# A change to a kernel

A Trainium2 kernel in raw Bass. Each change is traced through the code before it is run; then its result is given, and at the end why.

## The inputs

From the reference program:

~~~python
D_MODEL = 1024
BATCH = 1
SEQ = 256
DEPTH = 2
D_SSM = D_MODEL // 2
SSM_GROUP = 16
SSM_GROUPS = D_SSM // SSM_GROUP
SSM_STATE = 64
DT_MIN = 1e-3
DT_MAX = 1e-1
D_ATTN = D_MODEL - D_SSM
HEAD_DIM = 64
N_HEADS = D_ATTN // HEAD_DIM
MOBA_BLOCK = 256
MOBA_TOPK = 3
Q_CHUNK = 32
REL_BUCKETS = 32
REL_MAX_DIST = 128
CONV_WIDTH = 31
D_CONV = D_MODEL
FFN_HIDDEN = 2816
FFN_CONV_WIDTH = 3
N_EVEN = (DEPTH + 1) // 2
N_ODD = DEPTH // 2
EPS = 1e-6
_first_inputs = first_inputs
_narrow_inputs = first_inputs
GRID_W = 64
CTX_LEN = 256
N_MIXERS = 2
N_MLA = (DEPTH + 1) // 2
N_HYENA = DEPTH // 2
MLA_HEADS = 16
QK_NOPE = 64
QK_ROPE = 32
QK_DIM = QK_NOPE + QK_ROPE
V_HEAD = 64
Q_LORA = 512
KV_LORA = 256
ROPE_THETA = 10000.0
Q_BLOCK = 128
HY_BANDS = 16
HY_POS_DIM = 1 + 2 * HY_BANDS
HY_FILTER_HIDDEN = 64
HY_DECAY_SLOW = math.log(100.0) / 1.5
HY_DECAY_FAST = math.log(100.0) / 0.3
HY_FILTER_INIT = 0.02
D_FF = 2816
F32 = jnp.float32
_drawn_inputs = setup_inputs
def setup_inputs(seed=0):
    out = dict(first_inputs(seed))
    for name, value in second_inputs(seed + 1).items():
        if name != "x":
            out[name + "_2"] = value
    return out
def setup_inputs(seed=0):
    import zlib
    import numpy as np
    out = dict(_drawn_inputs(seed))
    spreads = {}
    factors = {'ctx_2': 8.0,
     'c_ctx_2': 8.0,
     'mod_b_2': 8.0,
     'norm_mix_g_2': 8.0,
     'norm_ffn_g_2': 22.964,
     'mla_w_dq_2': 8.0,
     'mla_g_q_2': 8.0,
     'mla_w_uq_2': 8.0,
     'mla_w_dkv_2': 6.514,
     'mla_g_kv_2': 8.0,
     'mla_w_uk_2': 8.0,
     'mla_w_uv_2': 6.418,
     'mla_w_o_2': 6.906,
     'hy_b_in_2': 8.0,
     'hy_conv_b_2': 8.0,
     'hy_f_b1_2': 4.041,
     'hy_f_freq1_2': 8.0,
     'hy_f_b2_2': 3.249,
     'hy_f_freq2_2': 8.0,
     'hy_decay_2': 4.539,
     'hy_b_out_2': 64.0,
     'ffn_conv_b_2': 61.019}
    for name, (base, spread) in spreads.items():
        noise = np.random.default_rng([zlib.crc32(name.encode()), seed]).standard_normal(out[name].shape)
        drawn = base * np.exp(spread * noise) if base else spread * noise
        out[name] = jnp.asarray(drawn.astype(out[name].dtype))
    for name, factor in factors.items():
        out[name] = (out[name] * factor).astype(out[name].dtype)
    return out
~~~

## The kernel

This version passes the check below. Parts that the changes do not touch are left out, as marked.

~~~python
import math
from contextlib import ExitStack
import numpy as np
import concourse.bass as bass
from concourse import mybir
F32 = mybir.dt.float32
F32R = mybir.dt.float32r
BF16 = mybir.dt.bfloat16
ALU = mybir.AluOpType
ACT = mybir.ActivationFunctionType
AX_X = mybir.AxisListType.X
P = 128
T = 256
D = 1024
DT = D // P
F = 2816
FT = F // P
EPS = 1e-6
CHUNK = 2048
SLOTS = 3
SSM_G, SSM_H, SSM_P = 32, 16, 64
ST = SSM_G * SSM_P // P
UT = SSM_G * SSM_H // P
HEADS, HD = 8, 64
TAPS = 31
PE_TAPS = 8
MH = 16
NOPE, ROPE, VH = 64, 32, 64
QL, KVL = 512, 256
KEYS = 2 * T
HY_HID = 64
MASKED = -1.0e30
# ... lines 33 to 39 left out
COL, _n = {}, 0
for _name, _rows in PAR:
    COL[_name] = _n
    _n += _rows
PAR_ROWS = _n
MOD_COLS = 384
# ... lines 46 to 52 stand in the diff
    t = np.arange(T)
    ident = np.eye(P, dtype=np.float32)
    half = ROPE // 2
# ... lines 56 to 89 left out
def tiled(w):
    return w.reshape(-1, P, w.shape[-1]).transpose(1, 0, 2)
# ... lines 92 to 98 left out
def weight_chunks(w):
# ... lines 100 to 105 left out
    for name, n in STREAM:
# ... lines 107 to 111 left out
        for c in range(n):
# ... lines 113 to 124 left out
            else:
                key = {"ab_in": "ab_w_in", "ab_out": "ab_w_out", "cm_out": "cm_w_out", "dq": "mla_w_dq_2", "mla_out": "mla_w_o_2",
                       "hy_out": "hy_w_out_2"}[name]
                yield columns_of(w[key][0], c, 256)
# ... lines 129 to 135 stand in the diff
    steps = np.repeat(w["ssm_log_dt"].reshape(ST, 2, 1), SSM_P, 2).reshape(ST, P)
    out["par"] = np.concatenate([steps if n == "log_dt" else w[n].reshape(-1, P) for n, _ in PAR]).T
    out["x_t"] = tiled(w["x"][0].T).reshape(P, -1)
# ... lines 139 to 141 left out
    bias = np.where(dist[:, :, None] >= 0, w["rel_bias"][bucket], np.float32(MASKED))
# ... lines 143 to 153 left out
class Count:
    def __init__(self, sem):
        self.sem, self.n = sem, 0
    def on(self, ins):
        ins.then_inc(self.sem, 1)
        self.n += 1
        return self.n
def build(nc, A, out):
    with ExitStack() as ctx:
# ... lines 163 to 165 left out
        def sem(name):
            if name not in names:
                names[name] = ctx.enter_context(nc.semaphore(name))
            return names[name]
        raw = [sb(f"raw{i}", [P, CHUNK]) for i in range(SLOTS)]
# ... lines 171 to 177 left out
        par = sb("par", [P, PAR_ROWS])
        mod = sb("mod", [P, 5, 48])
# ... lines 180 to 183 left out
        ones = sb("ones", [P, P])
        zeros = sb("zeros", [P, 512], BF16)
        eps = sb("eps", [P, 1])
        ARENA = 20992
        arena = sb("arena", [P, ARENA])
        def at(off, *shape):
            n = int(np.prod(shape))
            assert off + n <= ARENA, (off, shape)
            v = arena[:, off:off + n]
            if len(shape) == 2:
                v = v.rearrange("p (a b) -> p a b", a=shape[0])
            if len(shape) == 3:
                v = v.rearrange("p (a b c) -> p a b c", a=shape[0], b=shape[1])
            return v
        HALF = DT // 2 * MOD_COLS
        START_SLOTS = 3
        mod_acc = [at(START_SLOTS * HALF + i * 2 * MOD_COLS, 2, MOD_COLS) for i in range(3)]
        ffn0 = START_SLOTS * HALF + 3 * 2 * MOD_COLS
        gate_c, up_c, gate_s, act_f = (at(ffn0 + 512 * i, 2, T) for i in range(4))
        FREE = ffn0 + 4 * 512
        mod_w = [at((0 if i < START_SLOTS else FREE - START_SLOTS * HALF) + i * HALF, DT // 2, MOD_COLS) for i in range(MOD_SLOTS)]
        e_re, e_im = at(FREE, ST, T), at(FREE + ST * T, ST, T)
        TAIL = FREE + 2 * ST * T
# ... lines 207 to 214 stand in the diff
        back_a, back_b = (at(PREP + 3584 + 512 * i, 2, T) for i in range(2))
# ... lines 216 to 222 stand in the diff
        sig = at(FREE + DT * (T + TAPS - 1), 2, T)
        mean = at(FREE + DT * (T + TAPS - 1) + 512, T)
        diag = [at(ffn0 + i * P, P) for i in range(2 * PE_TAPS)]
        ctx_w = [at(i * DT * CTX_COLS, DT, CTX_COLS) for i in range(3)]
        v_mla = at(0, 2 * KEYS // T, D)
        mla_mod_w = [at(2 * KEYS // T * D + i * HALF, DT // 2, MOD_COLS) for i in range(MLA_MOD_SLOTS)]
        MLA_ACC = 2 * KEYS // T * D + MLA_MOD_SLOTS * HALF
        mla_mod_acc = [at(MLA_ACC + i * 2 * MOD_COLS, 2, MOD_COLS) for i in range(2)]
# ... lines 231 to 254 left out
        cols_ = sb("cols", [P, 23, 16])
# ... lines 256 to 266 left out
        bank = [ctx.enter_context(nc.psum_tensor(f"bank{i}", [P, 512], F32)) for i in range(8)]
        def half(b, e):
            return bank[b][:, e * T:(e + 1) * T]
        stream = []
        Q = {}
        def chunks(name, n):
            Q[name] = sum(k for _, k in stream)
            stream.append((name, n))
# ... lines 275 to 281 stand in the diff
        bank_free = sem("bank_free")
# ... lines 283 to 297 stand in the diff
                        ("hy_out", 4)):
            FILL[name] = _f
# ... lines 300 to 310 left out
        def norm_of(src, g, l=None, sh=0, kt=DT, width=D, parts=(h_hi, h_lo)):
# ... lines 312 to 318 left out
        for e in range(2):
            NORMS.append(norm_of(c_kv[:, :, e, :], column("mla_g_kv_2"), kt=KVL // P, width=KVL,
                                 parts=tuple(kv_part(v)[:, :, e, :] for v in (a_hi, a_lo))))
# ... lines 322 to 325 left out
        SQ, SCALED, H = [0], [0], [0]
# ... lines 327 to 331 left out
        PART = {"attention": [1, 2], "glu": [3, 4], "ssm": [5, 6], "mla_out": [7, 8, 9, 10], "hy_out": [11, 12, 13, 14]}
        HY_WINDOW, HY_TAPS, HY_FILTER, HY_TURN, HY_SPECTRUM = [0, 2], [1, 3], [5, 6], [6, 7, 8, 9], [8, 10]
        def tiles_of(v, p):
# ... lines 335 to 341 stand in the diff
                s = q % SLOTS
                more = 0 if i is None else 6 * i
                if q >= SLOTS:
                    sp.wait_ge(hi_done, q - SLOTS + 1 + more)
                    sp.wait_ge(lo_done, q - SLOTS + 1 + more)
                src = A["stream"][bass.ds(q + more, 1)].rearrange("o p n -> (o p) n")
                sp.dma_start(raw[s][:], src).then_inc(raw_landed[s], 16)
            def load_mod(m, i=None):
                more = 0 if i is None else 6 * i
                buf, landed, _, n = MOD_HALF[m]
                if m >= n:
                    sp.wait_ge(sem("mod_used"), m - n + 1 + more)
                src = A["mod_stream"][bass.ds(m + more, 1)].rearrange("o p (k n) -> (o p) k n", k=DT // 2)
                sp.dma_start(buf, src).then_inc(landed, 16)
            def load_ctx_mod(b):
                if b >= 3:
                    sp.wait_ge(sem("ctx_mod_done"), b - 2)
                sp.dma_start(ctx_w[b % 3], A["ctx_mod"][b].rearrange("p (k n) -> p k n", k=DT)).then_inc(sem(f"ctx_mod_landed{b % 3}"), 16)
            def load_plain(name, c0=0, c1=None):
                for c in range(c0, dict(stream)[name] if c1 is None else c1):
                    load(Q[name] + c)
            def load_ffn(f, b0):
# ... lines 364 to 366 left out
                with sp.Fori(0, 5) as i:
                    for e in range(2):
                        for j in range(3):
                            load(q + 2 + 3 * e + j, i)
                            if b0 is not None:
                                if e == j == 0:
                                    sp.wait_ge(sem("h_ready"), H[FFN_NORM[f] + 1])
                                load_mod(2 * b0 + 3 * e + j, i)
                load(q + 32)
# ... lines 376 to 402 stand in the diff
            load_plain("cm_in", 0, 5)
            sp.wait_ge(sem("mod_turned"), MB[1] + MOD_BLOCKS)
# ... lines 405 to 411 left out
                load_ctx_mod(b)
            load_plain("cm_out", 3)
            load_ffn(1, MB[3])
            for name in ("dq", "dkv"):
                load_plain(name)
                if name == "dq":
                    sp.wait_ge(sem("mod_used"), 2 * MB[4])
                    sp.dma_start(ctx_t, A["ctx_t"].rearrange("p (k t) -> p k t", k=DT)).then_inc(sem("ctx_landed"), 16)
                    for n, dst in (("rope_cos", rope_cos), ("rope_sin", rope_sin), ("turn", turn_w)):
                        sp.dma_start(dst, A[n]).then_inc(sem("rope_landed"), 16)
            for name in ("uq", "ukv", "mla_out"):
                load_plain(name)
            sp.wait_ge(sem("q_pe_ready"), 1)
# ... lines 425 to 427 left out
            sp.wait_ge(sem("mla_scores"), 2 * MH)
            sp.dma_start(pos, A["hy_z"]).then_inc(sem("hy_net_landed"), 16)
            sp.dma_start(hy_w[0], A["hy_f_w1_2"][0]).then_inc(sem("hy_net_landed"), 16)
# ... lines 431 to 444 left out
            for p in range(4):
                sp.wait_ge(sem("x_ready"), 20 + p + 1)
                sp.dma_start(out[:, 2 * p:2 * p + 2, :], tiles_of(x, p)).then_inc(sem("stored"), 16)
            sp.wait_ge(sem("stored"), 64)
        @block.gpsimd
        def _(pool):
# ... lines 451 to 478 stand in the diff
                    pool.wait_ge(sem("state_ready"), j)
                if j >= 2:
# ... lines 481 to 485 left out
                nc.gpsimd.tensor_tensor(s_[:, 1, :], back_a[:, 1, :], back_b[:, 0, :], ALU.add).then_inc(sem("state_ready"), 1)
            pool.wait_ge(sem("h_ready"), H[8])
# ... lines 488 to 490 left out
        def _(act):
# ... lines 492 to 498 left out
            def hi_upto(q):
                while nxt[0] <= min(q, NQ - 1):
                    hi(nxt[0])
                    nxt[0] += 1
            def square(n, p):
                nc.scalar.activation(tiles_of(sq, p), tiles_of(NORMS[n]["src"], p), ACT.Square).then_inc(sem("sq_ready"), 1)
            def norm_std(n):
                act.wait_ge(sem("norm_sum"), n + 1)
                if n:
                    act.wait_ge(sem("rstd_ready"), n)
                nc.scalar.activation(std[:], bank[7][:, 0:T], ACT.Sqrt, bias=eps[:, 0:1], scale=1.0 / NORMS[n]["width"])\
                    .then_inc(sem("std_ready"), 1)
            def norm_upper(n):
                v = NORMS[n]
                for p in range(v["kt"] // 2):
                    act.wait_ge(sem("scaled"), SCALED[n] + p + 1)
                    for k in range(2 * p, 2 * p + 2):
                        if v["l"] is None:
                            ins = nc.scalar.activation(v["parts"][0][:, k, :], hf[:, k, :], ACT.Copy)
                        else:
                            ins = nc.scalar.activation(v["parts"][0][:, k, :], hf[:, k, :], ACT.Identity,
                                                       bias=mod[:, v["l"], v["sh"] + k:v["sh"] + k + 1])
                    ins.then_inc(sem("upper_ready"), 1)
# ... lines 522 to 529 left out
            def projection_norm(name, n):
                for c in range(4):
                    if c < 3:
                        hi_upto(Q[name] + c + 3)
                    act.wait_ge(bank_free, FILL[name] + c + 1)
# ... lines 535 to 538 left out
            act.dma_start(par[:], A["par"]).then_inc(sem("par_landed"), 16)
            act.dma_start(x[:], A["x_t"].rearrange("p (k t) -> p k t", k=DT)).then_inc(sem("x_landed"), 16)
            act.dma_start(c_raw, A["ssm_c"].rearrange("p (e j c) -> p e j c", e=2, j=ST)).then_inc(sem("c_landed"), 16)
            act.dma_start(b_turned, A["ssm_b"].rearrange("p (e t s) -> p e t s", e=2, t=UT)).then_inc(sem("b_landed"), 16)
# ... lines 543 to 559 stand in the diff
                src = bank[4 + (FILL["ab_in"] + c) % 2][:].rearrange("p (a b) -> p a b", a=2)
                if c < 6:
                    dst = (u_t, q_t, k_t)[c // 2][:, (c % 2) * 2:(c % 2) * 2 + 2, :]
# ... lines 563 to 574 stand in the diff
                    k = 4 * (h % 2) + qt
                    ins = nc.scalar.activation(s, s, ACT.Exp, bias=small[:, k:k + 1], accum_out=small[:, k + 2:k + 3])
                ins.then_inc(sem("exp_ready"), 1)
                act.wait_ge(sem("probs_turned"), h + 1)
                nc.scalar.activation(pT[h % 2], bank[6][:].rearrange("p (a b) -> p a b", a=2), ACT.Copy).then_inc(sem("probs_t"), 1)
                act.wait_ge(sem("head_done"), h + 1)
                r = 64 * (h % 2)
                nc.scalar.activation(q_t[r:r + 64, h // 2, :], bank[7][r:r + 64, 0:T], ACT.Copy).then_inc(sem("att_out"), 1)
            act.wait_ge(sem("att_out"), HEADS)
# ... lines 584 to 606 left out
            def ffn(f):
                last, two = f == LAST_FFN, f >= 2
# ... lines 609 to 611 left out
                def step(s, q, i=None):
                    more = 0 if i is None else 6 * i
                    steps = done + s
                    act.wait_ge(chunk_done, q + 1 + more)
                    for e in range(2):
                        ins = nc.scalar.activation(gate_c[:, e, :], half(4, e), ACT.Identity,
                                                   scale=par[:, bass.ds(wb[center] + 2 * s + e, 1)],
                                                   bias=par[:, bass.ds(bb + 2 * s + e, 1)])
# ... lines 620 to 845 left out
        def _(dve):
            chain = Count(sem("dve_chain"))
            def link(ins):
                dve.wait_ge(chain.sem, chain.on(ins))
            nxt = [0]
            def lo(q, i=None):
                s = q % SLOTS
                dve.wait_ge(hi_done, q + 1 + (0 if i is None else 6 * i))
                nc.vector.tensor_tensor(w_lo[s][:], raw[s][:], w_hi[s][:].bitcast(F32), ALU.subtract).then_inc(lo_done, 1)
            def lo_upto(q):
                while nxt[0] <= min(q, NQ - 1):
                    lo(nxt[0])
# ... lines 858 to 863 stand in the diff
                ring = sums_of(b)
                acc = ring[b % len(ring)]
                if b >= len(ring):
                    dve.wait_ge(sem("mod_turned"), b - len(ring) + 1 + 3 * per)
                last = [None, None]
                for kt in range(DT):
                    kh, e = kt // 4, kt % 2
                    buf, landed, n, _ = MOD_HALF[2 * b + kh]
                    w = buf[:, kt % 4, :]
                    c = silu_c[:, c0 + kt:c0 + kt + 1]
                    if kt % 4 == 0:
                        dve.wait_ge(landed, n + 16 * per)
                    if kt < 2:
                        ins = nc.vector.tensor_scalar(acc[:, e, :], w, c, None, ALU.mult)
                    else:
                        if last[e] is None:
                            dve.wait_ge(sem("mod_used"), 2 * b + 1 + 6 * per)
                        else:
                            chain_wait(last[e])
                        ins = nc.vector.scalar_tensor_tensor(acc[:, e, :], w, c, acc[:, e, :], ALU.mult, ALU.add)
                    if kt == DT // 2 - 1 or kt == DT - 1 and not merge:
                        ins.then_inc(sem("mod_used"), 1)
                        last[e] = None
                    else:
                        last[e] = chain.on(ins)
                if merge:
                    chain_wait(last[1])
                    nc.vector.tensor_tensor(acc[:, 0, :], acc[:, 0, :], acc[:, 1, :], ALU.add).then_inc(sem("mod_used"), 1)
            more = [0]
            def chain_wait(n):
                dve.wait_ge(chain.sem, n + more[0])
            dt, dec, mag, th, k_, r_ = (cols_[:, i, :] for i in range(6))
            sn, cs = cols_[:, 8, :], cols_[:, 9, :]
# ... lines 897 to 902 left out
            def reduce_angle(dst, src, tmp):
# ... lines 904 to 913 left out
                pi = float(np.float32(3.1415925))
                return nc.vector.tensor_scalar(dst, dst, pi, -pi, ALU.min, ALU.max)
            link(reduce_angle(cols_[:, 6, :], th, k_))
            link(nc.vector.tensor_scalar(r_, cols_[:, 6, :], float(np.pi / 2), None, ALU.add))
# ... lines 918 to 927 stand in the diff
            link(nc.vector.tensor_tensor(n1, li, li, ALU.mult))
            link(nc.vector.tensor_tensor(den, n0, n1, ALU.add))
# ... lines 930 to 943 left out
            link(nc.vector.tensor_tensor(c_tmp[1], c_raw[:, 1], cib, ALU.mult))
            link(nc.vector.tensor_tensor(c_of[0], c_tmp[0], c_tmp[1], ALU.subtract))
# ... lines 946 to 961 stand in the diff
                dve.wait_ge(sem("rstd_ready"), n + 1)
            def norm(n):
                v = NORMS[n]
                if n:
                    dve.wait_ge(sem("h_ready"), H[n])
# ... lines 967 to 975 left out
                        ins = nc.vector.scalar_tensor_tensor(hf[:, k, :], v["src"][:, k, :], gain(k), rstd[:], ALU.mult, ALU.mult)
                    ins.then_inc(sem("scaled"), 1)
                def lower(p):
                    dve.wait_ge(sem("upper_ready"), SCALED[n] + p + 1)
                    for k in range(2 * p, 2 * p + 2):
                        up, low = v["parts"][0][:, k, :].bitcast(F32), v["parts"][1][:, k, :]
# ... lines 982 to 986 left out
                    ins.then_inc(sem("h_ready"), 1)
                scaled(0)
                for p in range(pairs):
                    if p + 1 < pairs:
# ... lines 991 to 1005 stand in the diff
                nc.vector.tensor_tensor(rot_a, bu, e_re[:, j, :].unsqueeze(1).broadcast_to([P, 2, T]), ALU.mult)
                nc.vector.tensor_tensor(rot_b, bu, e_im[:, j, :].unsqueeze(1).broadcast_to([P, 2, T]), ALU.mult).then_inc(sem("bu_used"), 1)
                dve.wait_ge(sem("bu_used"), j + 1)
                n0_ = chain.on(nc.vector.tensor_tensor(rot_w[:, 0, :], rot_a[:, 0, :], rot_b[:, 1, :], ALU.add))
                n1_ = chain.on(nc.vector.tensor_tensor(rot_w[:, 1, :], rot_a[:, 1, :], rot_b[:, 0, :], ALU.subtract))
                if j >= 2:
                    dve.wait_ge(sem("state_ready"), j - 1)
                for e, n in enumerate((n0_, n1_)):
                    chain_wait(n)
# ... lines 1015 to 1026 left out
            def head(h):
# ... lines 1028 to 1034 left out
                nc.vector.scalar_tensor_tensor(s, bank[3][:].rearrange("p (a b) -> p a b", a=2), HD ** -0.5,
                                               sq[:, 2 * (h % 4):2 * (h % 4) + 2, :], ALU.mult, ALU.add).then_inc(sem("scores_used"), 1)
                dve.wait_ge(sem("scores_used"), h + 1)
                nc.vector.tensor_reduce(small[:, k:k + 2], s, AX_X, ALU.max, negate=True).then_inc(sem("peak_ready"), 1)
                dve.wait_ge(sem("exp_ready"), h + 1)
                link(nc.vector.reciprocal(small[:, k + 2:k + 4], small[:, k + 2:k + 4]))
# ... lines 1041 to 1052 stand in the diff
            for p, n in enumerate(PART["attention"]):
                part_lower(n, tiles_of(h_lo, 2 + p), tiles_of(q_t, p), tiles_of(h_hi, 2 + p))
            for p, n in enumerate(PART["glu"]):
                part_lower(n, tiles_of(a_lo, p), tiles_of(y_ssm, p), tiles_of(a_hi, p))
            for p in range(2):
                dve.wait_ge(bank_free, FILL["glu"] + p + 1)
                nc.vector.tensor_tensor(tiles_of(u_t, p), tiles_of(u_t, p), tiles_of(y_ssm, p), ALU.mult).then_inc(sem("ssm_out"), 1)
# ... lines 1060 to 1082 left out
            def ffn(f, l, b0, c0):
                last, two = f == LAST_FFN, f >= 2
                q0, wb, wu, _, _ = ffn_columns(f)
                done = f * (FT // 2)
                def taps(dst, b, w, s):
                    n = [None, None]
                    shifts = ((0, 1), (2, -1)) if two else ((1, 1), (0, 2))
                    for k, (tap, d) in enumerate(shifts):
                        for e in range(2):
                            if k:
                                chain_wait(n[e])
                            o, src = (dst[:, e, d:], half(b, e)[:, 0:T - d]) if d > 0 else (dst[:, e, 0:T - 1], half(b, e)[:, 1:T])
# ... lines 1095 to 1234 left out
                nc.vector.tensor_tensor(tiles_of(h_lo, p), tiles_of(hf, p), tiles_of(h_hi, p).bitcast(F32), ALU.subtract).then_inc(sem("h_ready"), 1)
# ... lines 1236 to 1382 left out
        def _(pe):
# ... lines 1384 to 1392 left out
            def norm_sum(n):
                for p in range(NORMS[n]["kt"] // 2):
                    norm_pair(n, p)
            def mod_turn(b, column, i=None, parts=2):
                ring = sums_of(b)
                pe.wait_ge(sem("mod_used"), 2 * b + 2 + (0 if i is None else 6 * i))
                for n in range(3):
                    for e in range(parts):
                        ins = nc.tensor.matmul(bank[6][:, bass.ds(column + n, 1)], ring[b % len(ring)][:, e, n * P:(n + 1) * P], ones[:, 0:1],
# ... lines 1402 to 1414 stand in the diff
                    if c:
                        norm_pair(n, c - 1)
# ... lines 1417 to 1428 left out
            def feature_chunk(q, fill, kt, hh, hl, staged=None, order=None):
# ... lines 1430 to 1432 left out
                for n in range(tiles):
                    if n % 2 == 0 and fill + n // 2 >= 2:
                        pe.wait_ge(bank_free, fill + n // 2 - 1)
# ... lines 1436 to 1440 left out
                ins.then_inc(chunk_done, 1)
            def h_of(n):
# ... lines 1443 to 1455 stand in the diff
                pe.wait_ge(bank_free, fill - 1)
                for t in range(2):
                    for k in range(DT):
                        tok = slice(t * P, (t + 1) * P)
# ... lines 1460 to 1467 stand in the diff
                r = slice(32 * (j % 4), 32 * (j % 4) + 32)
                for e in range(2):
                    ins = nc.tensor.matmul(half(j % 3, e), b_turned[r, e, j // 4, :], u_t[r, j // 4, :], start=True, stop=True)
                ins.then_inc(sem("bu_ready"), 1)
            def y_of(j):
                pe.wait_ge(sem("state_ready"), j + 1)
                r = 32 * (j % 4)
                if j >= 8 and j % 4 == 0:
# ... lines 1476 to 1487 left out
            def head_out(h):
# ... lines 1489 to 1498 left out
                r = 64 * (h % 2)
                for kt in range(2):
                    ins = nc.tensor.matmul(bank[7][r:r + 64, 0:T], v_tok[:, kt, h * HD:(h + 1) * HD], hf[:, 4 + 2 * (h % 2) + kt, :],
                                           start=(kt == 0), stop=(kt == 1))
                ins.then_inc(sem("head_done"), 1)
            pe.wait_ge(bank_free, FILL["ab_in"] + 8)
            pe.wait_ge(sem("b_landed"), 16)
            pe.wait_ge(sem("c_ready"), 1)
            bu(0)
            bu(1)
            scores(0)
            for h in range(HEADS):
                if h + 1 < HEADS:
# ... lines 1512 to 1517 stand in the diff
            feature_chunk(Q["glu"], FILL["glu"], UT, a_hi, a_lo, part_of("glu"))
            projection("ab_out", 1, part_of("attention", "ssm"), [4, 5, 6, 7, 0, 1, 2, 3])
            def filter_layer(n):
                if n:
                    pe.wait_ge(sem("hy_hid"), 1)
# ... lines 1523 to 1525 left out
            def ffn(f, b0):
# ... lines 1527 to 1530 left out
                def up_gate(s, q, i=None, staged=None):
                    more = 0 if i is None else 6 * i
# ... lines 1533 to 1623 left out
            pe.wait_ge(sem("h_ready"), H[8])
# ... lines 1625 to 1649 left out
            pe.wait_ge(sem("h_ready"), H[11])
# ... lines 1651 to 1759 left out
    arrays, A = {}, {}
# ... lines 1761 to 1764 left out
        A[name] = nc.dram_tensor("in_" + name, a.shape, mybir.dt.from_np(a.dtype), kind="ExternalInput").ap()
# ... lines 1766 to 1769 left out
~~~

## The check

Each version is built for the chip and then run in the instruction-level simulator with its race detector on. The run must end, and the outputs must be finite and agree with the reference within bounds. A version can fail by a data race, a semaphore race, a deadlock, NaN or inf, wrong values, a read of memory that it has not written, or a refusal by the build. The simulator fills memory that was never written with NaN and refuses most reads of bytes that still belong to an earlier tile.

## Change 1, to the kernel above

~~~diff
--- before.py
+++ after.py
@@ -46,7 +46,10 @@
 MOD_BLOCKS = 6 * D // MOD_COLS
 MOD_SLOTS = 6
 MLA_MOD_SLOTS = 2
-FIRST_BLOCKS = 3 * D // MOD_COLS
+PM_COLS = 256
+PM_BLOCKS = 6 * D // PM_COLS
+PM_FIRST = 2 * D // PM_COLS
+PM_SLOTS, PM_LATE = 8, 6
 CTX_COLS = 256
 CTX_BLOCKS = 2 * D // CTX_COLS
 def consts():
@@ -129,7 +132,10 @@
 def laid_out(w):
     out = {}
     out["stream"] = np.stack([c.reshape(P, CHUNK) for c in weight_chunks(w)])
-    mods = [w["mod_w"][0], w["mod_w"][1], w["mod_w_2"][0], w["mod_w_2"][1]]
+    mods = [w["mod_w"][1], w["mod_w_2"][0], w["mod_w_2"][1]]
+    m = w["mod_w"][0]
+    out["mod_pe"] = np.stack([tiled(m[512 * kh:512 * kh + 512, PM_COLS * b:PM_COLS * b + PM_COLS]).reshape(P, -1)
+                              for b in range(PM_BLOCKS) for kh in range(2)])
     out["mod_stream"] = np.stack([tiled(m[512 * kh:512 * kh + 512, MOD_COLS * b:MOD_COLS * b + MOD_COLS]).reshape(P, -1)
                                   for m in mods for b in range(MOD_BLOCKS) for kh in range(2)])
     out["ctx_mod"] = np.stack([columns_of(w["mod_w_2"][0], b, CTX_COLS).reshape(P, -1) for b in range(CTX_BLOCKS)])
@@ -207,8 +213,13 @@
         u_t, q_t, k_t = (at(4 * T * i, UT, T) for i in range(3))
         v_tok = at(3 * 4 * T, 2, HEADS * HD)
         PREP = 4 * 4 * T
-        late_mod_w = [at(PREP + i * HALF, DT // 2, MOD_COLS) for i in range(MLA_MOD_SLOTS)]
-        late_mod_acc = [at(PREP + MLA_MOD_SLOTS * HALF + i * 2 * MOD_COLS, 2, MOD_COLS) for i in range(2)]
+        PM = DT // 2 * PM_COLS
+        pm_w = [at((0 if i < 4 else FREE - 4 * PM) + i * PM, DT // 2, PM_COLS) for i in range(PM_SLOTS)]
+        pm_late = [raw[i // 2][:, i % 2 * PM:(i % 2 + 1) * PM].rearrange("p (k n) -> p k n", k=DT // 2) for i in range(PM_LATE)]
+        e1, e2, pow_a, pow_b = (at(PREP + 512 * i, 2, ST, 16) for i in range(4))
+        pows = [at(PREP + 2048 + 2 * ST * i, 2, ST) for i in range(8)]
+        pow_sq = at(PREP + 2048 + 2 * ST * 8, 2, ST)
+        e_part = at(PREP + 2560, 2, 16, 16)
         rot_a, rot_b, rot_w = (at(PREP + 512 * i, 2, T) for i in range(3))
         z_buf = [at(PREP + 1536 + 512 * i, 2, T) for i in range(2)]
         s_buf = [at(PREP + 2560 + 512 * i, 2, T) for i in range(2)]
@@ -216,7 +227,8 @@
         b_turned = at(TAIL, 2, UT, P)
         c_turned = at(TAIL + 1024, 2, UT, P)
         y_ssm = at(TAIL + 2048, UT, T)
-        e_tmp = at(TAIL + 2048, ST * T // 4)
+        pm_acc = [at(PREP + 9 * 512, PM_COLS), at(TAIL + 3072, PM_COLS)]
+        silu_wide = at(TAIL + 3072 + PM_COLS, DT, 32)
         c_raw = hf[:, 0:4, :].rearrange("p (e a) (b c) -> p e (a b) c", e=2, c=32)
         c_tmp = [hf[:, 4 + 2 * i:6 + 2 * i, :].rearrange("p a (b c) -> p (a b) c", c=32) for i in range(2)]
         padded = at(FREE, DT, T + TAPS - 1)
@@ -275,7 +287,7 @@
         for _name, _count in STREAM:
             chunks(_name, _count)
         LAST_FFN = 3
-        MB = {0: 0, 1: MOD_BLOCKS, 3: 2 * MOD_BLOCKS, 4: 3 * MOD_BLOCKS}
+        MB = {1: 0, 3: MOD_BLOCKS, 4: 2 * MOD_BLOCKS}
         NQ = sum(k for _, k in stream)
         raw_landed = [sem(f"raw_landed{i}") for i in range(SLOTS)]
         hi_done, lo_done, chunk_done = sem("hi_done"), sem("lo_done"), sem("chunk_done")
@@ -283,15 +295,27 @@
         mod_landed = [sem(f"mod_landed{i}") for i in range(MOD_SLOTS)]
         mla_mod_landed = [sem(f"mla_mod_landed{i}") for i in range(MLA_MOD_SLOTS)]
         MOD_HALF, _n_ = [], {}
-        for m in range(2 * 4 * MOD_BLOCKS):
+        for m in range(2 * 3 * MOD_BLOCKS):
             j, stage = m % (2 * MOD_BLOCKS), m // (2 * MOD_BLOCKS)
-            late = stage == 0 and j >= 2 * FIRST_BLOCKS
-            n = MLA_MOD_SLOTS if late else (START_SLOTS, MOD_SLOTS, MOD_SLOTS, MLA_MOD_SLOTS)[stage]
-            two = late or stage == 3
-            buf, landed = ((late_mod_w if late else mla_mod_w, mla_mod_landed) if two else (mod_w, mod_landed))
+            two = stage == 2
+            n = MLA_MOD_SLOTS if two else MOD_SLOTS
+            buf, landed = (mla_mod_w, mla_mod_landed) if two else (mod_w, mod_landed)
             key = (two, j % n)
             _n_[key] = _n_.get(key, 0) + 16
             MOD_HALF.append((buf[j % n], landed[j % n], _n_[key], n))
+        pm_landed = [sem(f"pm_landed{i}") for i in range(PM_SLOTS)]
+        PM_PIECE, _n_ = [], [0] * PM_SLOTS
+        for m in range(2 * PM_BLOCKS):
+            k = m % PM_SLOTS if m < 2 * PM_FIRST else (m - 2 * PM_FIRST) % PM_LATE
+            _n_[k] += 16
+            PM_PIECE.append(((pm_w if m < 2 * PM_FIRST else pm_late)[k], pm_landed[k], _n_[k]))
+        def late_blocks(h):
+            return range(PM_FIRST + 3 * max(h - 1, 0), min(PM_FIRST + 3 * h, PM_BLOCKS))
+        def pm_part(b):
+            return half(3, b % 2) if b < PM_FIRST else half((7, 4)[b % 2], 1)
+        def pm_columns(b):
+            c = 2 * b if b < PM_FIRST else T + 2 * b
+            return bank[6 if b < PM_FIRST else 5][:, c:c + 2]
         FILL, _f = {}, 0
         for name, n in (("ab_in", 8), ("glu", 2), ("ab_out", 4), ("ffn0", 0), ("cm_in", 8), ("cm_out", 4), ("ffn1", 0),
                         ("dq", 2), ("dkv", 3), ("uq", 6), ("ukv", 16), ("mla_out", 4), ("ffn2", 0), ("hy_in", 12), ("hy_y", 4),
@@ -335,7 +359,7 @@
             return v[:, 2 * p:2 * p + 2, :]
         LANDED = [16 * (q // SLOTS + 1) for q in range(NQ)]
         def sums_of(b):
-            return late_mod_acc if FIRST_BLOCKS <= b < MOD_BLOCKS else mla_mod_acc if b >= MB[4] else mod_acc
+            return mla_mod_acc if b >= MB[4] else mod_acc
         @block.sync
         def _(sp):
             def load(q, i=None):
@@ -376,27 +400,40 @@
                 if b0 is not None:
                     for kh in range(2):
                         load_mod(2 * b0 + 30 + kh)
-            for b in range(FIRST_BLOCKS):
-                for kh in range(2):
-                    load_mod(2 * b + kh)
-            load_plain("ab_in", 0, 3)
-            sp.wait_ge(sem("mod_turned"), FIRST_BLOCKS)
-            for b in range(FIRST_BLOCKS, MOD_BLOCKS):
-                c = b - FIRST_BLOCKS
-                if c < 5:
-                    load_plain("ab_in", c + 3, c + 4)
-                elif c == 5:
-                    load_plain("glu")
-                else:
-                    load_plain("ab_out", c - 6, c - 5)
-                for kh in range(2):
-                    load_mod(2 * b + kh)
-            sp.wait_ge(sem("h_ready"), H[1])
-            for h in range(HEADS):
+            def load_pm(m):
+                buf, landed, _ = PM_PIECE[m]
+                first = 0 if m < 2 * PM_FIRST else 2 * PM_FIRST
+                n = PM_LATE if first else PM_SLOTS
+                if m >= first + n:
+                    sp.wait_ge(sem("pm_used"), m - n + 1)
+                sp.dma_start(buf, A["mod_pe"][m].rearrange("p (k n) -> p k n", k=DT // 2)).then_inc(landed, 16)
+            def load_bias(h):
                 if h >= 4:
                     sp.wait_ge(sem("scores_used"), h - 3)
                 sp.dma_start(sq[:, 2 * (h % 4):2 * (h % 4) + 2, :], A["bias"][h].rearrange("p (t k) -> p t k", t=2))\
                     .then_inc(sem(f"bias_back{h // 4}"), 16)
+            for m in range(2 * PM_FIRST):
+                load_pm(m)
+                if m == 11:
+                    load_plain("ab_in", 0, 1)
+            load_plain("ab_in", 1, 6)
+            sp.wait_ge(sem("h_ready"), H[1])
+            for h in range(4):
+                load_bias(h)
+            load_plain("ab_in", 6)
+            load_plain("glu")
+            load_plain("ab_out", 0, 2)
+            sp.wait_ge(hi_done, Q["ab_out"] + 2)
+            sp.wait_ge(lo_done, Q["ab_out"] + 2)
+            for h in range(1, HEADS):
+                for b in late_blocks(h):
+                    load_pm(2 * b)
+                    load_pm(2 * b + 1)
+                if h <= 4:
+                    load_bias(h + 3)
+            sp.wait_ge(sem("pm_used"), 2 * PM_BLOCKS)
+            for c in range(2, 4):
+                load(Q["ab_out"] + c)
             for c in range(2, 4):
                 load(Q["ab_out"] + c)
             load_ffn(0, MB[1])
@@ -451,28 +488,6 @@
             done = Count(sem("pool_chain"))
             def link(ins):
                 pool.wait_ge(done.sem, done.on(ins))
-            pool.wait_ge(sem("theta_ready"), 1)
-            pr, pi, qr, qi, t0, t1 = (cols_[:, i, :] for i in range(12, 18))
-            m = 1
-            for step in range(8):
-                n = min(m, T // 4)
-                for t in range(0, m, n):
-                    tmp = e_tmp[:, 0:ST * n].rearrange("p (a b) -> p a b", a=ST)
-                    br, bi = (v.unsqueeze(2).broadcast_to([P, ST, n]) for v in (pr, pi))
-                    lo, up = slice(t, t + n), slice(m + t, m + t + n)
-                    nc.gpsimd.tensor_tensor(e_re[:, :, up], e_re[:, :, lo], br, ALU.mult)
-                    link(nc.gpsimd.tensor_tensor(tmp, e_im[:, :, lo], bi, ALU.mult))
-                    link(nc.gpsimd.tensor_tensor(e_re[:, :, up], e_re[:, :, up], tmp, ALU.subtract))
-                    nc.gpsimd.tensor_tensor(e_im[:, :, up], e_re[:, :, lo], bi, ALU.mult)
-                    link(nc.gpsimd.tensor_tensor(tmp, e_im[:, :, lo], br, ALU.mult))
-                    link(nc.gpsimd.tensor_tensor(e_im[:, :, up], e_im[:, :, up], tmp, ALU.add))
-                nc.gpsimd.tensor_tensor(qr, pr, pr, ALU.mult)
-                nc.gpsimd.tensor_tensor(qi, pi, pi, ALU.mult)
-                link(nc.gpsimd.tensor_tensor(t0, pr, pi, ALU.mult))
-                nc.gpsimd.tensor_tensor(pr, qr, qi, ALU.subtract)
-                link(nc.gpsimd.tensor_tensor(pi, t0, t0, ALU.add))
-                m *= 2
-            nc.gpsimd.tensor_copy(t1, t0).then_inc(sem("e_ready"), 1)
             for j in range(ST):
                 pool.wait_ge(sem("scan_done"), j + 1)
                 if j >= 1:
@@ -543,17 +558,28 @@
             act.dma_start(ident[:], A["ident"]).then_inc(sem("ident_landed"), 16)
             act.wait_ge(sem("par_landed"), 16)
             nc.scalar.activation(silu_c[:], par[:, COL["c"]:COL["c"] + 24], ACT.Silu).then_inc(sem("silu_c_ready"), 1)
+            act.wait_ge(sem("const_ready"), 1)
+            nc.scalar.activation(silu_wide[:, :, 0], par[:, COL["c"]:COL["c"] + DT], ACT.Silu).then_inc(sem("wide_ready"), 1)
             nc.scalar.activation(cols_[:, 0, :], par[:, COL["log_dt"]:COL["log_dt"] + ST], ACT.Exp).then_inc(sem("dt_ready"), 1)
             act.wait_ge(sem("decay_ready"), 1)
             nc.scalar.activation(cols_[:, 2, :], cols_[:, 1, :], ACT.Exp).then_inc(sem("mag_ready"), 1)
             act.wait_ge(sem("angle_ready"), 1)
             nc.scalar.activation(cols_[:, 8:10, :], cols_[:, 6:8, :], ACT.Sin).then_inc(sem("sin_ready"), 1)
+            def pm_copy(b):
+                act.wait_ge(sem("pm_used"), 2 * b + 2)
+                if b >= 2:
+                    act.wait_ge(sem("pm_turned"), b - 1)
+                nc.scalar.activation(pm_acc[b % 2], pm_part(b), ACT.Copy).then_inc(sem("pm_copied"), 1)
             act.wait_ge(sem("x_landed"), 16)
-            for p in range(4):
-                square(0, p)
-            norm_std(0)
+            for b in range(PM_FIRST):
+                if b < 4:
+                    square(0, b)
+                if b == 6:
+                    norm_std(0)
+                    hi_upto(0)
+                pm_copy(b)
+            norm_upper(0)
             hi_upto(2)
-            norm_upper(0)
             for c in range(8):
                 q = Q["ab_in"] + c
                 act.wait_ge(chunk_done, q + 1)
@@ -563,12 +589,13 @@
                 else:
                     dst = v_tok[:, :, (c - 6) * 256:(c - 5) * 256]
                 if c == 0:
-                    act.wait_ge(sem("mod_used"), 2 * FIRST_BLOCKS)
-                    act.wait_ge(sem("mod_turned"), FIRST_BLOCKS)
+                    act.wait_ge(sem("pm_used"), 2 * PM_FIRST)
                 nc.scalar.activation(dst, src, ACT.Copy).then_inc(bank_free, 1)
                 hi_upto(q + 3)
             pT = [hf[:, 4 + 2 * i:6 + 2 * i, :] for i in range(2)]
             for h in range(HEADS):
+                for b in late_blocks(h):
+                    pm_copy(b)
                 act.wait_ge(sem("peak_ready"), h + 1)
                 for qt in range(2):
                     s = hf[:, 2 * (h % 2) + qt, :]
@@ -858,6 +885,7 @@
                     nxt[0] += 1
             nc.vector.memset(ones[:], 1.0)
             nc.vector.memset(eps[:], EPS)
+            nc.vector.memset(silu_wide, 0.0)
             nc.vector.memset(zeros[:], 0.0).then_inc(sem("const_ready"), 1)
             def mod_block(b, c0, i=None, merge=False):
                 per = 0 if i is None else i
@@ -918,10 +946,6 @@
             reduce_angle(cols_[:, 7, :], r_, k_).then_inc(sem("angle_ready"), 1)
             dve.wait_ge(sem("sin_ready"), 1)
             dve.wait_ge(sem("mag_ready"), 1)
-            nc.vector.memset(e_re[:, :, 0:1], 1.0)
-            nc.vector.memset(e_im[:, :, 0:1], 0.0)
-            nc.vector.tensor_copy(cols_[:, 12, :], cs)
-            nc.vector.tensor_copy(cols_[:, 13, :], sn).then_inc(sem("theta_ready"), 1)
             nc.vector.tensor_tensor(abr, mag, cs, ALU.mult)
             link(nc.vector.tensor_tensor(abi, mag, sn, ALU.mult))
             nc.vector.tensor_tensor(n0, lr, lr, ALU.mult)
@@ -946,16 +970,46 @@
             nc.vector.tensor_tensor(c_tmp[0], c_raw[:, 0], cib, ALU.mult)
             link(nc.vector.tensor_tensor(c_tmp[1], c_raw[:, 1], crb, ALU.mult))
             nc.vector.scalar_tensor_tensor(c_of[1], c_tmp[0], -1.0, c_tmp[1], ALU.mult, ALU.subtract).then_inc(sem("c_ready"), 1)
-            dve.wait_ge(sem("silu_c_ready"), 1)
-            for b in range(4):
-                mod_block(b, 0)
+            nc.vector.tensor_copy(pows[0][:, 0, :], cs)
+            link(nc.vector.tensor_copy(pows[0][:, 1, :], sn))
+            for k in range(7):
+                p, p2 = pows[k], pows[k + 1]
+                square = chain.on(nc.vector.tensor_tensor(pow_sq, p, p, ALU.mult))
+                nc.vector.scalar_tensor_tensor(p2[:, 1, :], p[:, 0, :], 2.0, p[:, 1, :], ALU.mult, ALU.mult)
+                chain_wait(square)
+                link(nc.vector.tensor_tensor(p2[:, 0, :], pow_sq[:, 0, :], pow_sq[:, 1, :], ALU.subtract))
+            for e in (e1, e2):
+                nc.vector.memset(e[:, 0, :, 0:1], 1.0)
+                ins = nc.vector.memset(e[:, 1, :, 0:1], 0.0)
+            link(ins)
+            for k in range(4):
+                m = 1 << k
+                for e, p in ((e2, pows[k]), (e1, pows[4 + k])):
+                    lo_, up = e[:, :, :, 0:m], e[:, :, :, m:2 * m]
+                    pr, pi = (p[:, i, :].unsqueeze(1).unsqueeze(3).broadcast_to([P, 2, ST, m]) for i in range(2))
+                    nc.vector.tensor_tensor(pow_a[:, :, :, 0:m], lo_, pr, ALU.mult)
+                    link(nc.vector.tensor_tensor(pow_b[:, :, :, 0:m], lo_, pi, ALU.mult))
+                    nc.vector.tensor_tensor(up[:, 0], pow_a[:, 0, :, 0:m], pow_b[:, 1, :, 0:m], ALU.subtract)
+                    link(nc.vector.tensor_tensor(up[:, 1], pow_a[:, 1, :, 0:m], pow_b[:, 0, :, 0:m], ALU.add))
+            def e_pair(g):
+                j = slice(2 * g, 2 * g + 2)
+                a, b = ([e[:, i, j, :].unsqueeze(k).broadcast_to([P, 2, 16, 16]) for i in range(2)] for e, k in ((e1, 3), (e2, 2)))
+                er, ei = (v[:, j, :].rearrange("p j (a b) -> p j a b", b=16) for v in (e_re, e_im))
+                nc.vector.tensor_tensor(er, a[0], b[0], ALU.mult)
+                link(nc.vector.tensor_tensor(e_part, a[1], b[1], ALU.mult))
+                link(nc.vector.tensor_tensor(er, er, e_part, ALU.subtract))
+                nc.vector.tensor_tensor(ei, a[0], b[1], ALU.mult)
+                link(nc.vector.tensor_tensor(e_part, a[1], b[0], ALU.mult))
+                link(nc.vector.tensor_tensor(ei, ei, e_part, ALU.add))
             def mod_out(l, b, name, row, first=0, last=48):
                 dve.wait_ge(sem("mod_turned"), b)
                 bias = par[:, COL[name] + row + first:COL[name] + row + last]
                 link(nc.vector.tensor_tensor(mod[:, l, first:last], bank[6][:, first:last], bias, ALU.add))
-            for b in range(4, FIRST_BLOCKS):
-                mod_block(b, 0)
-            mod_out(0, FIRST_BLOCKS, "mod_b", 0, 0, 24)
+            def first_mod_out(b0, b1):
+                dve.wait_ge(sem("pm_turned"), b1)
+                bias = par[:, COL["mod_b"] + 2 * b0:COL["mod_b"] + 2 * b1]
+                src = bank[6][:, 0:2 * b1] if b0 == 0 else bank[5][:, T + 2 * b0:T + 2 * b1]
+                link(nc.vector.tensor_tensor(mod[:, 0, 2 * b0:2 * b1], src, bias, ALU.add))
             def norm_rstd(n):
                 dve.wait_ge(sem("std_ready"), n + 1)
                 nc.vector.reciprocal(rstd[:], std[:]).then_inc(sem("rstd_ready"), 1)
@@ -991,15 +1045,14 @@
                         scaled(p + 1)
                     lower(p)
             lo_upto(0)
+            first_mod_out(0, PM_FIRST)
             dve.wait_ge(sem("x_landed"), 16)
             dve.wait_ge(sem("c_ready"), 1)
             norm(0)
             lo_upto(2)
             for c in range(8):
-                mod_block(FIRST_BLOCKS + c, 0, merge=True)
+                e_pair(c)
                 lo_upto(Q["ab_in"] + c + 3)
-            dve.wait_ge(bank_free, FILL["ab_in"] + 8)
-            mod_out(0, MOD_BLOCKS, "mod_b", 0, 24, 48)
             def ssm_tile(j):
                 dve.wait_ge(sem("bu_ready"), j + 1)
                 bu = bank[j % 3][:].rearrange("p (a b) -> p a b", a=2)
@@ -1041,12 +1094,12 @@
                 for qt in range(2):
                     ins = nc.vector.tensor_scalar(s[:, qt, :], s[:, qt, :], small[:, k + 2 + qt:k + 3 + qt], None, ALU.mult)
                 ins.then_inc(sem("probs_ready"), 1)
-            dve.wait_ge(sem("e_ready"), 1)
             for h in range(HEADS):
                 ssm_tile(2 * h)
                 ssm_tile(2 * h + 1)
                 head(h)
             y_out(UT - 1)
+            first_mod_out(PM_FIRST, PM_BLOCKS)
             def part_lower(n, dst, src, up):
                 dve.wait_ge(sem("part_hi"), n)
                 nc.vector.tensor_tensor(dst, src, up.bitcast(F32), ALU.subtract).then_inc(sem("part_ready"), 1)
@@ -1402,13 +1455,30 @@
                                                start=(e == 0), stop=(e == parts - 1))
                 ins.then_inc(sem("mod_turned"), 1)
             pe.wait_ge(sem("const_ready"), 1)
-            for b in range(4):
-                mod_turn(b, 3 * b)
-            pe.wait_ge(sem("ident_landed"), 16)
-            for b in range(4, FIRST_BLOCKS):
-                mod_turn(b, 3 * b)
+            def pm_block(b):
+                if b >= 2:
+                    pe.wait_ge(sem("pm_copied"), b - 1)
+                for kh in range(2):
+                    buf, landed, n = PM_PIECE[2 * b + kh]
+                    pe.wait_ge(landed, n)
+                    for g in range(4):
+                        ins = nc.tensor.matmul(pm_part(b)[32 * g:32 * g + 32, :], silu_wide[:, 4 * kh + g, :], buf[:, g, :],
+                                               start=(kh == 0), stop=(kh == 1))
+                    ins.then_inc(sem("pm_used"), 1)
+            def pm_turn(b):
+                pe.wait_ge(sem("pm_copied"), b + 1)
+                for n in range(2):
+                    ins = nc.tensor.matmul(pm_columns(b)[:, n:n + 1], pm_acc[b % 2][:, n * P:(n + 1) * P], ones[:, 0:1], start=True, stop=True)
+                ins.then_inc(sem("pm_turned"), 1)
+            pe.wait_ge(sem("wide_ready"), 1)
+            for b in range(PM_FIRST):
+                pm_block(b)
+                if b:
+                    pm_turn(b - 1)
                 if b == 4:
                     norm_sum(0)
+            pm_turn(PM_FIRST - 1)
+            pe.wait_ge(sem("ident_landed"), 16)
             def projection(name, n, staged, order=None):
                 for c in range(4):
                     feature_chunk(Q[name] + c, FILL[name] + c, DT, h_hi, h_lo, None if c else staged, order)
@@ -1443,13 +1513,8 @@
                 return sem("h_ready"), [H[n] + p + 1 for p in range(NORMS[n]["kt"] // 2)]
             def part_of(*names):
                 return sem("part_ready"), [v for name in names for v in PART[name]]
-            def late_turn(c):
-                b = FIRST_BLOCKS + c
-                mod_turn(b, 3 * b, parts=1)
             for c in range(6):
                 feature_chunk(Q["ab_in"] + c, FILL["ab_in"] + c, DT, h_hi, h_lo, staged=None if c else h_of(0))
-                if c:
-                    late_turn(c - 1)
             for c in range(6, 8):
                 q, fill = Q["ab_in"] + c, FILL["ab_in"] + c
                 chunk_ready(q)
@@ -1460,8 +1525,6 @@
                         ins = three(half(4 + fill % 2, t), w_at(q, k, DT, 0, 256), (h_hi[:, k, tok], h_lo[:, k, tok]),
                                     k == 0, k == DT - 1, swap=True)
                 ins.then_inc(chunk_done, 1)
-                late_turn(c - 1)
-            late_turn(7)
             def bu(j):
                 if j >= 3:
                     pe.wait_ge(sem("bu_used"), j - 2)
@@ -1512,6 +1575,12 @@
                     bu(2 * h + 2)
                     bu(2 * h + 3)
                     scores(h + 1)
+                for b in late_blocks(h):
+                    pm_block(b)
+                    if b > PM_FIRST:
+                        pm_turn(b - 1)
+                if h == HEADS - 1:
+                    pm_turn(PM_BLOCKS - 1)
                 y_of(2 * h)
                 y_of(2 * h + 1)
                 head_out(h)
~~~

### Trace

1. Hunks in order.
   - Constants: `PM_COLS` 256, `PM_BLOCKS` 24, `PM_FIRST` 8, `PM_SLOTS, PM_LATE` 8, 6.
   - `laid_out`: layer 0 leaves `mod_stream` and goes to `mod_pe`, 48 pieces.
   - Arena: `pm_w`, `pm_late` (aliases `raw`), `e1`, `e2`, `pow_*`, `pows`, `e_part`, `pm_acc`, `silu_wide`.
   - `MB`, `MOD_HALF` and `sums_of`: three stages are left.
   - New helpers: `PM_PIECE`, `late_blocks`, `pm_part` (bank 3, then 7/4), `pm_columns` (bank 6, then 5).
   - SP: new load order with `load_pm`, `load_bias`, and the end of `ab_out`.
   - Pool: the power table is removed, with `theta_ready` and `e_ready`.
   - ACT: `wide_ready`, `pm_copy`. DVE: power table, `e_pair`, `first_mod_out`. PE: `pm_block`, `pm_turn`; `late_turn` is removed.

2. Does the arena hold the new buffers without overlap? PM is 4·256 = 1024. FREE is 4608+2304+2048 = 8960, and TAIL is 8960+8192 = 17152. `pm_w[0..3]` take 0–4096 (u_t, q_t, k_t, v_tok). `pm_w[4..7]` take 8960–13056, inside `e_re`. `pm_acc[0]` is 8704–8960 and starts where `back_b` ends (4096+3584+1024 = 8704). `pm_acc[1]` is 20224–20480 and `silu_wide` is 20480–20736, below 20992. ACT writes u_t only after `act.wait_ge(sem("pm_used"), 2 * PM_FIRST)`. `e_pair` follows `first_mod_out(0, PM_FIRST)`, which waits `pm_turned` 8. These aliases close.

3. Are the block ranges complete? `late_blocks(0)` is range(8,8), `late_blocks(1)` is 8–10, `late_blocks(3)` is 14–16, `late_blocks(5)` is 20–22, `late_blocks(6)` is 23, and `late_blocks(7)` is empty. All 16 late blocks are covered once, and `pm_used` ends at 48. `PM_PIECE` counts carry on from the first stage: slots 0–5 have 32 after the first 16 pieces, so piece 16 waits for 48. That agrees with the increments.

4. Is the matrix product right? `silu_wide[:, k, 0]` holds the condition column and the other 31 columns are 0 by memset; `const_ready` comes after that memset. Each of four groups writes 32 partitions with start on kh 0 and stop on kh 1, in its own quadrant, so no group clears another's bits. `pm_turn` sums 128 partitions with `ones`, adding four partial rows and zeros. The values are right.

5. Can the new waits lock up? SP loads pieces 0–11, then `ab_in` 0, then 12–15, each needing only `pm_used` m−7. `ab_in` 3 needs hi and lo of chunk 0: ACT does `hi_upto(0)` at b = 6 and DVE `lo_upto(0)`. `norm_std(0)` at b = 6 needs the sums issued by PE at b = 4. In the heads, PE runs `pm_block` for h after `scores(h+1)`, and ACT begins head h with `pm_copy` of the same blocks. SP's `load_bias(4)` needs `scores_used` 1, which comes from head 0. No cycle is seen.

6. PSUM in the first stage. `pm_part(b)` is `half(3, b % 2)`. ACT reads it after `act.wait_ge(sem("pm_used"), 2 * b + 2)`. PE's block b+1 waits `pm_copied` ≥ b, so copies 0..b−1 only. Trip b = 1: ACT copies block 1 from columns 256–511 of bank 3 once `pm_used` is 4. PE enters block 2 when `pm_copied` is 1, which is copy 0, and writes columns 0–255 of bank 3 in all four quadrants. The only other holds on block 2 are its pieces 4 and 5, among the eight loaded up front, and `pm_turn(0)`, which also waits for copy 0. Nothing orders copy 1 with block 2. Bytes are disjoint, but the Trainium skill's PSUM page says a TensorE write and a ScalarE access to one bank and quadrant at once collide, disjoint columns included, and that a guard must be by bank. This is a possible bank conflict on every pair b, b+1 of the first stage. If the check compares bytes only, it is not seen.

7. Late stage: blocks alternate banks 7 and 4, so the copy of one and the writing of the next are in different banks. `head_out` writes bank 7 columns 0–255; its probabilities come from ACT after `pm_copy` of that head. `pm_turn` writes bank 5 columns from 256+16. The banks of `y_of` stand in lines left out, so their sharing is not decided here.

8. Late pieces in `raw`. SP waits `hi_done` and `lo_done` for `Q["ab_out"] + 2`. ACT's `hi_upto(q + 3)` at c = 7 and DVE's `lo_upto` reach chunk 10, so the count is 11. Chunks 8, 9, 10 are all consumed before `pm_late` overwrites `raw`. Before `ab_out` 2 is loaded, `pm_used` 48 is awaited. Both directions close.

9. The end of `ab_out`. The diff adds `for c in range(2, 4):` / `load(Q["ab_out"] + c)` and the old pair of lines stays as context just below. Is it loaded twice? The hunk's new length of 40 lines includes both, so yes. With `glu` as one chunk (one `feature_chunk` takes it), `Q["ab_out"]` is 9. The queue issues q = 11, 12, 11, 12, in slots 2, 0, 2, 0.

10. What holds the second load of 11? `load` waits `hi_done` and `lo_done` ≥ q − 3 + 1 = 9, already met, since 11 was awaited earlier. So the second DMA into `raw[2]` goes out while the first may still be in flight, and while ACT or DVE may read. The Trainium skill's DMA page states that two DMAs through one engine are not ordered, so one queue does not help. Two writes of the same 128×2048 words have nothing between them. The bytes are equal, but the access is still a race.

11. The readers: chunk 11's conversion waits for `LANDED[11]` = 16·(3+1) = 64. It reads `raw[2]` while the second copy is writing. The two DMAs also share `raw_landed[2]`, so 64 can be met by a mix of both completions. The extra 16 makes 80, the value that q = 14 waits for, so that later conversion can start before its own data land: wrong weights follow. The same holds for `raw[0]`, q = 12 and q = 15.

12. DVE table: `pows` reach the 128th power; `e2` uses powers 1–8 and `e1` 16–128. `e_pair` multiplies the 16×16 pairs to 256 steps, with operands of at most four dims. The diff removes the waits on both, so dropping `e_ready` and `theta_ready` leaves no printed waiter behind.

13. Forecast. The duplicate load is certain in the code: overlapping unordered writes to `raw[2]` and `raw[0]` and reads beside them. The shared bank 3 may be met still earlier. Both are data races. The mixed count on `raw_landed` is the rival, a semaphore race, and stale weights would come after. A data race is the likeliest first report.

Verdict before the run: it fails with a data race (chance of passing: 4 in 100).

### Result

The version failed with a data race.

~~~text
PsumBankConflict: PSUM bank conflict (core 0): PE WRITE(bank3) and the earlier Activation READ(bank3) both use PSUM bank 3, partitions 0-31, and nothing orders them: the earlier instruction is Activation instruction #12 and engine PE is only synchronized with Activation instructions through #7.
Prior Instruction I-980 : ACT Activation wait:S[pm_used]>=2 out=[dt.float32@arena_set+8704:[[20992, 128], [1, 256]]] in=[dt.float32@bank3_set:[[512, 128], [1, 256]], 0, 1, 0] func=ActivationFunctionType.Copy  update:S[pm_copied]++1
Current Instruction I-7441 :  PE Matmult wait:S[pm_landed2]>=16 out=[dt.float32@bank3_set+256:[[512, 32], [1, 256]]] in=[dt.float32@arena_set+2048:[[20992, 128], [1, 256]], dt.float32@arena_set+20480:[[20992, 128], [1, 32]]] start_tensor_calc=True stop_tensor_calc=False tile_size=(128, 32) tile_position=(0, 0) 
~~~

## Trying a fix

Step 6 names this: I-980 is copy 0 reading columns 0–255 of bank3, I-7441 is block 1 writing from +256 without a wait. Separate banks are one cure. Bank 7 beside `att_out`, likely banks 4 and 5 beside `y_of`, and step 9's duplicate load need mending too.

~~~diff
--- before.py
+++ after.py
@@ -313,8 +313,7 @@
             return range(PM_FIRST + 3 * max(h - 1, 0), min(PM_FIRST + 3 * h, PM_BLOCKS))
         def pm_part(b):
-            return half(3, b % 2) if b < PM_FIRST else half((7, 4)[b % 2], 1)
+            return half(2 + b % 2, 0) if b < PM_FIRST else half(7, 1)
         def pm_columns(b):
-            c = 2 * b if b < PM_FIRST else T + 2 * b
-            return bank[6 if b < PM_FIRST else 5][:, c:c + 2]
+            return bank[6][:, 2 * b:2 * b + 2] if b < PM_FIRST else half(7, 1)[:, 0:2]
         FILL, _f = {}, 0
         for name, n in (("ab_in", 8), ("glu", 2), ("ab_out", 4), ("ffn0", 0), ("cm_in", 8), ("cm_out", 4), ("ffn1", 0),
@@ -433,6 +432,4 @@
                     load_bias(h + 3)
             sp.wait_ge(sem("pm_used"), 2 * PM_BLOCKS)
-            for c in range(2, 4):
-                load(Q["ab_out"] + c)
             for c in range(2, 4):
                 load(Q["ab_out"] + c)
@@ -597,4 +594,6 @@
                 for b in late_blocks(h):
                     pm_copy(b)
+                    act.wait_ge(sem("pm_turned"), b + 1)
+                    nc.scalar.activation(mod[:, 0, 2 * b:2 * b + 2], pm_columns(b), ACT.Copy).then_inc(sem("pm_taken"), 1)
                 act.wait_ge(sem("peak_ready"), h + 1)
                 for qt in range(2):
@@ -1007,7 +1006,7 @@
                 link(nc.vector.tensor_tensor(mod[:, l, first:last], bank[6][:, first:last], bias, ALU.add))
             def first_mod_out(b0, b1):
-                dve.wait_ge(sem("pm_turned"), b1)
+                dve.wait_ge(sem("pm_taken" if b0 else "pm_turned"), b1 - b0)
                 bias = par[:, COL["mod_b"] + 2 * b0:COL["mod_b"] + 2 * b1]
-                src = bank[6][:, 0:2 * b1] if b0 == 0 else bank[5][:, T + 2 * b0:T + 2 * b1]
+                src = bank[6][:, 0:2 * b1] if b0 == 0 else mod[:, 0, 2 * b0:2 * b1]
                 link(nc.vector.tensor_tensor(mod[:, 0, 2 * b0:2 * b1], src, bias, ALU.add))
             def norm_rstd(n):
@@ -1577,9 +1576,8 @@
                     scores(h + 1)
                 for b in late_blocks(h):
+                    pe.wait_ge(sem("att_out"), h)
                     pm_block(b)
-                    if b > PM_FIRST:
-                        pm_turn(b - 1)
-                if h == HEADS - 1:
-                    pm_turn(PM_BLOCKS - 1)
+                    pm_turn(b)
+                    pe.wait_ge(sem("pm_taken"), b - PM_FIRST + 1)
                 y_of(2 * h)
                 y_of(2 * h + 1)
~~~

Early blocks alternate banks 2 and 3, so the existing `pm_copied` wait guards each bank. Late blocks use only bank 7: PE waits for `att_out`, then ACT takes each block's two columns into `mod` before PE goes on. DVE adds the bias after 16 takes. The duplicate load is gone. The new handshake appears free of cycles; left-out lines and the untried power table are the remaining risk. Chance of passing: 72 in 100.

The patched version failed with a data race.

~~~text
RaceCondition: Single-core race (core 0)
WRITE(arena) without proper synchronization with prior op READ(arena) which is DVE instruction #371, but this WRITE is only synchronized with DVE instructions through #370. The current op is SDMA packets on HWDGE queue of SP (qSPDynamicHW) engines 0,1,2,3,4,5,6,7,8,9,10,11,12,13,14,15 (#84 on engine 0).
Prior Instruction I-3556 : DVE TensorScalarPtr wait:S[mod_landed0]>=R[DVE_tmp_3553] out=[dt.float32@arena_set+4608:[[20992, 128], [1, 384]]] in=[dt.float32@arena_set:[[20992, 128], [1, 384]], dt.float32@silu_c_set:[[24, 128], [1, 1]]] op0=AluOpType.mult reverse0=False op1=AluOpType.bypass reverse1=False apply_transpose=False is_tensor_scalar_addr=False is_scalar_tensor_tensor=False is_tensor_tensor_scan=False negate_second_output=False  update:S[dve_chain]++1
[cut]
~~~

### A second try, on top of the first

The first patch cured the bank fault; another one that it hid now shows. I-3556 is the `kt` 0 multiply of `mod_block`, reading `arena` 0, `mod_w[0]`. A later SP transfer overwrites it; the message is cut, but `load_mod` in the `Fori` is the likely writer. `if m >= n` is decided while the code is built. With `MB[1]` now 0, m is 0–5 and n is 6, so no `mod_used` wait exists in any of five trips. `if b >= len(ring)` likewise drops the `mod_turned` wait for blocks 0–2. Numbering must start at piece 6, block 3: waits then begin at 1, never negative. Six early DVE and three PE increments supply the missing counts; stream index and `MOD_HALF` shift along.

~~~diff
--- before.py
+++ after.py
@@ -288,5 +288,5 @@
             chunks(_name, _count)
         LAST_FFN = 3
-        MB = {1: 0, 3: MOD_BLOCKS, 4: 2 * MOD_BLOCKS}
+        MB = {1: 3, 3: 3 + MOD_BLOCKS, 4: 3 + 2 * MOD_BLOCKS}
         NQ = sum(k for _, k in stream)
         raw_landed = [sem(f"raw_landed{i}") for i in range(SLOTS)]
@@ -295,5 +295,5 @@
         mod_landed = [sem(f"mod_landed{i}") for i in range(MOD_SLOTS)]
         mla_mod_landed = [sem(f"mla_mod_landed{i}") for i in range(MLA_MOD_SLOTS)]
-        MOD_HALF, _n_ = [], {}
+        MOD_HALF, _n_ = [None] * 6, {}
         for m in range(2 * 3 * MOD_BLOCKS):
             j, stage = m % (2 * MOD_BLOCKS), m // (2 * MOD_BLOCKS)
@@ -375,5 +375,5 @@
                 if m >= n:
                     sp.wait_ge(sem("mod_used"), m - n + 1 + more)
-                src = A["mod_stream"][bass.ds(m + more, 1)].rearrange("o p (k n) -> (o p) k n", k=DT // 2)
+                src = A["mod_stream"][bass.ds(m - 6 + more, 1)].rearrange("o p (k n) -> (o p) k n", k=DT // 2)
                 sp.dma_start(buf, src).then_inc(landed, 16)
             def load_ctx_mod(b):
@@ -995,5 +995,7 @@
                 a, b = ([e[:, i, j, :].unsqueeze(k).broadcast_to([P, 2, 16, 16]) for i in range(2)] for e, k in ((e1, 3), (e2, 2)))
                 er, ei = (v[:, j, :].rearrange("p j (a b) -> p j a b", b=16) for v in (e_re, e_im))
-                nc.vector.tensor_tensor(er, a[0], b[0], ALU.mult)
+                ins = nc.vector.tensor_tensor(er, a[0], b[0], ALU.mult)
+                if g < 6:
+                    ins.then_inc(sem("mod_used"), 1)
                 link(nc.vector.tensor_tensor(e_part, a[1], b[1], ALU.mult))
                 link(nc.vector.tensor_tensor(er, er, e_part, ALU.subtract))
@@ -1469,4 +1471,6 @@
                 for n in range(2):
                     ins = nc.tensor.matmul(pm_columns(b)[:, n:n + 1], pm_acc[b % 2][:, n * P:(n + 1) * P], ones[:, 0:1], start=True, stop=True)
+                    if n == 0 and b < 3:
+                        ins.then_inc(sem("mod_turned"), 1)
                 ins.then_inc(sem("pm_turned"), 1)
             pe.wait_ge(sem("wide_ready"), 1)
~~~

Each reload of a weight slot again waits for its last reader, and each reuse of a sum buffer waits for its turn; trip 0 meets the early counts. Six pieces per trip match six slots, three blocks match three sums, so the shift keeps every residue of the loop. Left-out lines must take all their block numbers from `MB`; a literal there would be off by three. Chance of passing: 80 in 100.

The patched version passed the check.

The pass confirms that the bank conflict and the `arena` race are gone; it does not prove the late-block hunk or the dropped load alone, and the version was not run on a chip. The late blocks are now ordered one after another: PE waits for `pm_taken` after each. Block 1 was not "without a wait": it had `pm_landed2`. The banks of `y_of` were a guess, and "must start" is too strong: any form that keeps both the `mod_used` and the `mod_turned` wait from the second trip on would order these accesses.

## Why change 1 failed

The Trainium skill's PSUM page decides: guard by bank and quadrant. It reports error status and wrong reads even at disjoint columns, so a chip overlapping the two is harmed. Before the change DVE made these products in `arena`. The second rule is that a build-time guard holds for all trips of a runtime loop; `MB[1]` was then 16, so m was at least 32 and both waits were emitted.

The trace in hindsight. Step 6 decided the first fault. It worked the pair copy 1 with block 2; the message names copy 0 with block 1, where no `pm_copied` wait exists. Its doubt whether the check compares bytes only is settled: banks count. Step 13 put the doubled load first but allowed that bank 3 may be met earlier, as it was. The doubled load (steps 9 to 11) is real in the code, was not reported by the first run, and was removed by the first patch.

Missed: step 1 lists `MB`, but step 5 does not follow it into `load_mod` and `mod_block`. The second message names the read in `mod_block` and an SP write into `arena`; as it is cut, that `load_mod` is the writer is inferred, and the pass of the second patch supports it. Step 7 leaves out ACT's `att_out` read of bank 7 beside the next head's late block (order partly in left-out lines). Step 8 and the chunk numbers rested on left-out `STREAM` sizes.

To carry over. When two engines use one PSUM bank in the same quadrant, even at disjoint columns such as the two halves of a double buffer, check that something orders them, starting with the first trips that skip a wait. When a base index such as `MB` is renumbered, recheck every build-time guard, such as `if m >= n:` or `if b >= len(ring):`, used inside a runtime loop.
